# A change to a kernel

A Trainium2 kernel in Tile. Each change is traced through the code before it is run; then its result is given, and at the end why.

## The inputs

From the reference program:

~~~python
D_MODEL = 1024
BATCH = 1
SEQ = 256
DEPTH = 2
D_MIX = D_MODEL
HEAD_DIM = 64
RWKV_WIDTH = D_MIX // 2
RWKV_HEADS = RWKV_WIDTH // HEAD_DIM
MOBA_WIDTH = D_MIX - RWKV_WIDTH
MOBA_HEADS = MOBA_WIDTH // HEAD_DIM
DECAY_LORA = 64
ICLR_LORA = 64
GATE_LORA = 128
RWKV_PROJ = 3 * RWKV_WIDTH + DECAY_LORA + ICLR_LORA + GATE_LORA
MOBA_PROJ = 3 * MOBA_WIDTH
D_PROJ = RWKV_PROJ + MOBA_PROJ
LNX_EPS = 64e-5
MOBA_BLOCK = 256
MOBA_TOPK = 3
MOBA_Q_CHUNK = 16
REL_BUCKETS = 32
REL_MAX_DISTANCE = 1024
MEM_LEN = 256
XATTN_HEADS = 4
XATTN_HEAD_DIM = D_MODEL // XATTN_HEADS
D_FF = ((8 * D_MODEL // 3 + 127) // 128) * 128
FFN_RES_WEIGHT = 0.5
NORM_EPS = 1e-6
kernel_name = "hybrid_rwkv7_moba_macaron"
_drawn_inputs = setup_inputs
def setup_inputs(seed: int = 0) -> dict:
    key = jax.random.key(seed)
    ks = iter(jax.random.split(key, 40))
    f32 = jnp.float32
    def nrm(shape, scale):
        return scale * jax.random.normal(next(ks), shape, f32)
    def dense(fan_in, fan_out):
        return nrm((DEPTH, fan_in, fan_out), fan_in ** -0.5)
    def gain(n):
        return 1.0 + nrm((DEPTH, n), 0.02)
    W = RWKV_WIDTH
    return {
        "x": nrm((BATCH, SEQ, D_MODEL), 1.0),
        "mem": nrm((BATCH, MEM_LEN, D_MODEL), 1.0),
        "rel_bias": nrm((MOBA_HEADS, REL_BUCKETS), 0.5),
        "final_norm_g": 1.0 + nrm((D_MODEL,), 0.02),
        "ffn1_norm_g": gain(D_MODEL),
        "ffn1_w_in": dense(D_MODEL, 2 * D_FF),
        "ffn1_w_out": dense(D_FF, D_MODEL),
        "mix_norm_g": gain(D_MODEL),
        "w_mix_in": dense(D_MODEL, D_PROJ),
        "w_mix_out": dense(D_MIX, D_MODEL),
        "rwkv_mu": jax.random.uniform(next(ks), (DEPTH, RWKV_PROJ), f32),
        "rwkv_w0": jnp.linspace(-6.0, -1.0, W, dtype=f32)[None, :] + nrm((DEPTH, W), 0.1),
        "rwkv_w_up": nrm((DEPTH, DECAY_LORA, W), 0.5 * DECAY_LORA ** -0.5),
        "rwkv_a0": nrm((DEPTH, W), 0.1),
        "rwkv_a_up": dense(ICLR_LORA, W),
        "rwkv_g_up": dense(GATE_LORA, W),
        "rwkv_k_k": 0.85 + nrm((DEPTH, W), 0.02),
        "rwkv_k_a": 1.0 + nrm((DEPTH, W), 0.02),
        "rwkv_r_k": nrm((DEPTH, RWKV_HEADS, HEAD_DIM), 0.1),
        "rwkv_ln_g": gain(W),
        "rwkv_ln_b": nrm((DEPTH, W), 0.02),
        "xattn_norm_g": gain(D_MODEL),
        "mem_norm_g": gain(D_MODEL),
        "xattn_w_q": dense(D_MODEL, D_MODEL),
        "xattn_w_kv": dense(D_MODEL, 2 * D_MODEL),
        "xattn_w_o": dense(D_MODEL, D_MODEL),
        "ffn2_norm_g": gain(D_MODEL),
        "ffn2_w_in": dense(D_MODEL, 2 * D_FF),
        "ffn2_w_out": dense(D_FF, D_MODEL),
    }
def setup_inputs(seed=0):
    import zlib
    import numpy as np
    out = dict(_drawn_inputs(seed))
    spreads = {}
    factors = {'final_norm_g': 3.007,
     'ffn1_norm_g': 4.018,
     'rwkv_w_up': 2.992,
     'rwkv_a0': 2.693,
     'rwkv_k_k': 8.0,
     'rwkv_k_a': 4.998,
     'rwkv_ln_g': 5.605,
     'rwkv_ln_b': 5.243,
     'xattn_norm_g': 8.0,
     'mem_norm_g': 8.0,
     'ffn2_norm_g': 5.361}
    for name, (base, spread) in spreads.items():
        noise = np.random.default_rng([zlib.crc32(name.encode()), seed]).standard_normal(out[name].shape)
        drawn = base * np.exp(spread * noise) if base else spread * noise
        out[name] = jnp.asarray(drawn.astype(out[name].dtype))
    for name, factor in factors.items():
        out[name] = (out[name] * factor).astype(out[name].dtype)
    return out
~~~

## The kernel

This version passes the check below. Parts that the changes do not touch are left out, as marked.

~~~python
import math
from functools import partial
from itertools import islice
from contextlib import ExitStack, nullcontext
import concourse.bass as bass
import concourse.tile as tile
from concourse import mybir
FT = mybir.dt.float32
FR = mybir.dt.float32r
I32 = mybir.dt.int32
AF = mybir.ActivationFunctionType
OP = mybir.AluOpType
AX = mybir.AxisListType
D = 1024
S = 256
L = 2
DFF = 2816
NB = DFF // 256
KT = D // 128
CH = 64
NCH = S // CH
NORM_EPS = 1e-6
LNX_EPS = 64e-5
DECAY_C = math.exp(-0.5)
NEG = -1e30
XA, XBB, XY = 1.3, 0.0, 1.2
XI, XM, XC, XG = 1.0, 2.6, 1.2, 1.0
SQ = 3
AF_, AO = (7, 5), (3, 3)
HN, HM = 2, ("square", "scaled")
TURN = 5
CU = {"b": 1, "ffn": 1, "out": 1, "tail": 2, "a": 2, "q": 2, "qk": 1, "v": 1, "w": 1}
RS = -0.5 * (3.0 / 8.0) ** 3
WB = 5
HEAP = {"e": 15, "xn": 4, "kv": 2, "sv": 2, "mo": 6, "ym": 2}
SMALL = {"k1": 6, "k2": 4, "k3": 2, "k4": 4, "n16": 4, "n8": 4, "n1": 6, "nr": 4}
BANKS = {"acc": 4, "tr": 2, "pm": 2}
G_FFN1, G_MIX, G_XA, G_MEM, G_FFN2 = 0, 8, 16, 24, 32
P_MU, P_W0, P_A0, P_KK, P_KA, P_RK, P_LNG, P_LNB = 40, 54, 58, 62, 66, 70, 74, 78
NPAR = 82
C_ID, C_MB, C_MK, C_HT, C_IND, C_SCAN, C_HB, C_HM, C_TM, C_PAR = 0, 128, 256, 384, 512, 640, 896, 1024, 1028, 1032
NCON = 1034
def body(tc, ctx, I, out):
    nc = tc.nc
    cons = ctx.enter_context(tc.tile_pool(name="cons", bufs=1))
    wp = ctx.enter_context(tc.tile_pool(name="wp", bufs=1))
    hp = ctx.enter_context(tc.tile_pool(name="hp", bufs=1))
    sp = ctx.enter_context(tc.tile_pool(name="sp", bufs=1))
    ps = ctx.enter_context(tc.tile_pool(name="ps", bufs=1, space=bass.MemoryType.PSUM))
    dr = ctx.enter_context(tc.tile_pool(name="dr", bufs=1, space=bass.MemoryType.DRAM))
    V = nc.vector
    A = nc.scalar
    count = [0]
    loads = []
    marks, hold = {}, []
    def nm(p):
        count[0] += 1
        return f"{p}{count[0]}"
    def H(shape, dt=FT, name="h", tag="e"):
        return hp.tile(shape, dt, name=nm(name), tag=tag, bufs=HEAP[tag])
    def SM(shape, dt=FT, name="s", tag="sm"):
        return sp.tile(shape, dt, name=nm(name), tag=tag, bufs=SMALL.get(tag, 8))
    def BANK(tag):
        return ps.tile([128, 512], FT, name=nm(tag), tag=tag, bufs=BANKS[tag])
    def tt(out_, a, b, op):
        return V.tensor_tensor(out=out_, in0=a, in1=b, op=op)
    def stt(out_, a, s, b, op0, op1):
        V.scalar_tensor_tensor(out_, a, s, b, op0=op0, op1=op1)
    def copy(out_, in_, **k):
        return A.activation(out_, in_, AF.Copy, **k)
    def split(hi, lo, src, behind=()):
        copy(hi, src)
        with after(behind):
            tt(lo, src, hi.bitcast(FT), OP.subtract)
    def in_two(z):
        return z[:, 0:256], z[:, 256:512]
    def after(ins):
        return tc.issue_after(ins[0]) if ins else nullcontext()
    def mm(o, a, b, start=True, stop=True):
        return nc.tensor.matmul(o, a, b, start=start, stop=stop, skip_group_check=True).ins
    def mm3(o, a, b, first, last):
        mm(o, a[0], b[0], first, False)
        mm(o, a[0], b[1], False, False)
        return mm(o, a[1], b[0], False, last)
    def load(src, cuts, heap=False):
        raw = wp.tile([128, 2048], FT, name=nm("raw"), tag="raw", bufs=2)
        loads.append(nc.sync.dma_start(raw, src).ins)
        halves, pieces = [], []
        for i in range(2):
            if heap:
                hi, lo = (H([128, 1024], FR, "wb") for _ in range(2))
            else:
                hi, lo = (wp.tile([128, 1024], FR, name=nm(t), tag=t, bufs=WB) for t in ("whi", "wlo"))
# ... lines 94 to 99 left out
    def unit(src, cuts, heap=False, behind=(), low=()):
        halves, pieces = preload.pop() if preload else load(src, cuts, heap)
        with ExitStack() as st:
            if hold and hold.pop():
                for m in HM:
                    st.enter_context(tc.issue_after(marks[m]))
            for i, z in enumerate(pieces):
                with after(behind if 2 * i >= len(pieces) else []):
                    split(*z, low)
        return halves
    def rsqrt(v, n, tag):
        r = SM([128, n], name="rs", tag=tag)
        t = SM([128, n], name="rt", tag=tag)
        V.tensor_scalar(r.bitcast(I32), v.bitcast(I32), -0.5, float(0x5F3759DF), op0=OP.mult, op1=OP.add)
        def square():
            if n == 1:
                stt(t, r, v, r, OP.mult, OP.mult)
            else:
                tt(t, r, r, OP.mult)
                tt(t, t, v, OP.mult)
        square()
        stt(t, t, -10.0 / 3.0, t, OP.add, OP.mult)
        stt(r, t, 5.0, r, OP.add, OP.mult)
        square()
        stt(r, t, -3.0 * (8.0 / 3.0) ** 2, r, OP.add, OP.mult)
        return r
    x = [cons.tile([128, D], FT, name=f"x{t}") for t in range(2)]
    con = cons.tile([128, NCON], FT, name="con")
    par = cons.tile([128, L, NPAR], FT, name="par")
    nc.scalar.dma_start(par[:, 0, 0:8], I["params"][:, 0, 0:8])
    ident = con[:, C_ID:C_ID + 128]
    omu = cons.tile([128, L, 14], FT, name="omu")
    aux = cons.tile([128, L, 12], FT, name="aux")
    def constants(i):
        with tc.issue_after(loads[-1]):
            c = slice(128 + 227 * i, min(355 + 227 * i, NCON))
            nc.sync.dma_start(con[:, c], I["consts"][:, c])
    def aux_params():
        with tc.issue_after(loads[-1]):
            nc.sync.dma_start(par[:, 0, 8:NPAR], I["params"][:, 0, 8:NPAR])
            nc.sync.dma_start(par[:, 1, :], I["params"][:, 1, :])
        V.tensor_scalar(omu, par[:, :, P_MU:P_MU + 14], -1.0, 1.0, op0=OP.mult, op1=OP.add)
        V.tensor_scalar(aux[:, :, 0:4], par[:, :, P_KK:P_KK + 4], -RS, None, op0=OP.mult)
        V.tensor_scalar(aux[:, :, 4:8], par[:, :, P_KA:P_KA + 4], -1.0, None, op0=OP.mult)
        V.tensor_scalar(aux[:, :, 8:12], par[:, :, P_LNG:P_LNG + 4], RS, None, op0=OP.mult)
    def norm_rows(xt):
        ss = SM([128, 2], name="ss", tag="n2")
        for n in range(2):
            junk = SM([128, 512], name="junk", tag="k2")
            marks["square"] = A.activation(junk, xt[:, n * 512:(n + 1) * 512], AF.Square, scale=1.0 / 32.0,
                                           accum_out=ss[:, n:n + 1]).ins
        v = SM([128, 1], name="v", tag="n1")
        V.tensor_scalar(v, ss[:, 0:1], ss[:, 1:2], NORM_EPS, op0=OP.add, op1=OP.add)
        return rsqrt(v, 1, "n1")
    def spread(rs):
        p = BANK("tr")
        for t, r in enumerate(rs):
            rb = SM([128, 128], name="rb", tag="k1")
            V.tensor_scalar(rb, r.to_broadcast([128, 128]), RS, None, op0=OP.mult)
            nc.tensor.transpose(p[:, t * 128:(t + 1) * 128], rb, ident)
        rT = H([128, S], name="rT", tag="mo")
        copy(rT, p[:, 0:S])
        return rT
    def norm_T(xt, put):
        r = norm_rows(xt)
        rows = [SM([128, 512], name="xs", tag="k2") for _ in range(2)]
        for n, xs in enumerate(rows):
            marks["scaled"] = V.tensor_scalar(xs, xt[:, n * 512:(n + 1) * 512], r, RS, op0=OP.mult,
                                              op1=OP.mult).ins
        def turn(behind):
            for n, xs in enumerate(rows):
                p = BANK("tr").rearrange("p (k t) -> p k t", k=4)
                with after(behind):
                    for k in range(4):
                        nc.tensor.transpose(p[:, k, :], xs[:, k * 128:(k + 1) * 128], ident)
                put(n, p)
        return turn
    def XT(tag="xn"):
        return [H([128, 2, 2, S], FR, "xt", tag) for _ in range(4)]
    def tok(xT, k, t):
        return tuple(xT[k // 2][:, k % 2, i, t * 128:(t + 1) * 128] for i in range(2))
    def feat(xT, k):
        return tuple(xT[k // 2][:, k % 2, i, :] for i in range(2))
    def put_pair(xT, j, src):
        split(xT[j][:, :, 0, :], xT[j][:, :, 1, :], src)
    def normed(g):
        xT = []
        def do(t, later=False):
            if not xT:
                xT.extend(XT())
            def put(n, p):
                for k in range(4):
                    kk = 4 * n + k
                    hi, lo = tok(xT, kk, t)
                    copy(hi, p[:, k, :], scale=g[:, kk:kk + 1])
                    stt(lo, p[:, k, :], g[:, kk:kk + 1], hi.bitcast(FT), OP.mult, OP.subtract)
            turn = norm_T(x[t], put)
            return turn if later else turn([])
        return xT, do
    def proj_b(xT, ws):
        ws = [tuple(a.rearrange("p (k n) -> p k n", k=2) for a in h) for h in ws]
        acc = []
        for t in range(2):
            acc.append(BANK("acc"))
            for k in range(KT):
                mm3(acc[t], tok(xT, k, t), tuple(a[:, k % 2, :] for a in ws[k // 2]),
                    k == 0, k == KT - 1)
            yield acc[t]
    ready = []
    def ahead(src, u):
        if u == 0:
            ready.clear()
        ready.extend(unit(src[u], CU["b"], True))
    def col_a(acc, xT, w):
        w = tuple(a.rearrange("p (k m) -> p k m", k=KT) for a in w)
        for k in range(KT):
            mm3(acc, tuple(a[:, k, :] for a in w), feat(xT, k), k == 0, k == KT - 1)
    def proj_a(xT, src, cuts, low=()):
        acc = BANK("acc").rearrange("p (c t) -> p c t", c=2)
        for c, w in enumerate(unit(src, cuts, low=low)):
            col_a(acc[:, c, :], xT, w)
        return acc
    def proj_out(lhs, src, nk, scale, post, following=None, split_tail=False):
        acc = [[BANK("acc") for _ in range(2)] for _ in range(2)]
        nu = nk // 2
        def do(w, k, t, n):
            return mm3(acc[t][n], lhs(k, t), tuple(a[:, n * 512:(n + 1) * 512] for a in w),
                       k == 0, k == nk - 1)
# ... lines 228 to 241 left out
        for t in range(2):
            early = 2 * t if split_tail or following is not None else 0
            steps = [(n, i) for i in range(early) for n in range(2)]
            steps += [(n, i) for n in range(2) for i in range(early, 4)]
            for m, (n, i) in enumerate(steps):
                with after([done] if apart and t and m == 0 else []):
                    done = do(w[i], nk - 4 + i, t, n)
                if turn and m == TURN:
                    turn([done])
                if i == 3:
                    xs = x[t][:, n * 512:(n + 1) * 512]
                    if scale:
                        stt(xs, acc[t][n], scale[t], xs, OP.mult, OP.add)
                    else:
                        tt(xs, acc[t][n], xs, OP.add)
            turn = post(t, apart and t == 0)
            if t and following is not None:
                hold[:] = [1] * HN
            yield
    def run(gen):
        for _ in gen:
            pass
    def ffn(xT, w_in, w_out, post, following, early=None, first=None, scale=None):
        early = early or {}
        hT = [None] * (DFF // 256)
        def put_h(j, i, p):
            if hT[j] is None:
                hT[j] = H([128, 2, 2, S], FR, "hT")
            split(hT[j][:, i, 0, :], hT[j][:, i, 1, :], p)
        p = BANK("tr").rearrange("p (k t) -> p k t", k=2)
        for t, acc in enumerate(first or proj_b(xT, ready)):
            h = SM([128, 256], name="h", tag="k1")
            A.activation(h, acc[:, 0:256], AF.Silu, **({"scale": scale[0][t]} if scale else {}))
# ... lines 275 to 279 left out
        for j in range(2, DFF // 128):
            sums = []
            for half_ in unit(w_in[j], CU["ffn"]):
# ... lines 283 to 289 left out
                copy(z, acc[:, S:2 * S])
                tt(z, acc[:, 0:S], z, OP.add)
                if scale and not sums:
                    tt(z, z, scale[1], OP.mult)
# ... lines 294 to 302 left out
    def memory():
# ... lines 304 to 306 left out
        for i in range(19):
            j, n = i % 8, i % 8 // 4
            with tc.issue_after(loads[-1]):
                if i < 8:
                    c = slice(j % 4 * 256, j % 4 * 256 + 256)
# ... lines 312 to 327 left out
    def mem_load(l):
        if l == 0:
            return mems
        m = [H([128, 4, S], name="memT", tag="sv") for _ in range(2)]
        for n in range(2):
            nc.gpsimd.dma_start(m[n].rearrange("p c t -> p (c t)"), scr_mem[n])
        return m
    def mem_operand(m):
        mT = XT()
        for j in range(4):
            src = m[j // 2][:, 2 * (j % 2):2 * (j % 2) + 2, :]
            copy(mT[j][:, :, 0, :], src)
            marks["memory" if j else "first"] = tt(mT[j][:, :, 1, :], src, mT[j][:, :, 0, :].bitcast(FT), OP.subtract).ins
        return mT
    def xattn(l, xT, kTf, vx, post, following):
        v, vgen = vx
        kT = XT("e")
        for j in range(4):
            with after([marks["chunk", 1]]):
                put_pair(kT, j, kTf[j // 2][:, 2 * (j % 2):2 * (j % 2) + 2, :])
        qT = XT("e")
        oT = [None] * 4
        P_ = {}
        def scores(h):
            put_pair(qT, h, proj_a(xT, I["w_q"][l, h], CU["q"], () if h else [marks["scaled"]]))
            s = BANK("pm").rearrange("p (t m) -> p t m", t=2)
            for t in range(2):
# ... lines 355 to 390 left out
        og = proj_out(lambda k, t: tok(oT, k, t), I["w_o"][l], KT, None, post, following)
        next(og)
        mixv(3)
        run(og)
    scr_t = dr.tile([8, 384], FT, name="scr_t")
    scr_b = dr.tile([128, 8 * 384], FT, name="scr_b")
    table = []
    def bias_load():
        oh = SM([32, S], name="oh", tag="k2")
        rel = SM([32, 8], name="rel", tag="n16")
        table.extend((rel, oh))
        with tc.issue_after(loads[-1]):
            nc.sync.dma_start(oh, I["onehot"])
            nc.sync.dma_start(rel, I["rel_t"])
    def moba_bias():
        rel, oh = table
        u = SM([8, 384], name="u", tag="k2")
        V.memset(u[:, 256:384], NEG)
        p = BANK("pm")
        mm(p[0:8, 0:S], rel, oh)
        copy(u[:, 0:S], p[0:8, 0:S], scale=8.0)
        nc.gpsimd.dma_start(scr_t, u)
    def bias_copies(i):
        t = scr_t[:, :]
        with tc.issue_after(loads[-1]):
            nc.gpsimd.dma_start(scr_b[16 * i:16 * i + 16],
                                bass.AP(tensor=t.tensor, offset=t.offset, ap=[[0, 16], [1, 8 * 384]]))
    def moba(qT, kT, v, yT):
# ... lines 419 to 421 left out
        def load_bias(p):
            if p < 4:
                bias[p] = SM([128, 2, S], name="bp", tag="k3")
                nc.gpsimd.dma_start(bias[p], bass.AP(
                    tensor=scr.tensor, offset=scr.offset + 2 * p * 384 + 127,
                    ap=[[8 * 384 - 1, 128], [384, 2], [1, S]]))
# ... lines 428 to 430 left out
        def scores(p):
# ... lines 432 to 439 left out
            for e in range(2):
# ... lines 441 to 443 left out
                for t in range(2):
                    V.tensor_tensor_reduce(lg[:, cols[t]], s[e][:, cols[t]], bias[p][:, e, 128 * (1 - t):S],
                                           -0.125, -NEG, OP.add, OP.min, m[:, t:t + 1])
                    A.activation(lg[:, cols[t]], lg[:, cols[t]], AF.Exp, bias=m[:, t:t + 1], scale=-1.0,
                                 accum_out=z[:, t:t + 1])
# ... lines 449 to 452 left out
        def turned(p):
            lg = probs.pop(p)
            q = [BANK("acc")[:, 0:384].rearrange("p (k t) -> p k t", k=3) for _ in range(2)]
            for e in range(2):
                for k in range(3):
                    nc.tensor.transpose(q[e][:, k, :], lg[e][:, k * 128:(k + 1) * 128], ident)
            pT = [SM([128, 3, 128], name="mpT", tag="k4") for _ in range(2)]
            for e in range(2):
                copy(pT[1 - e], q[1 - e])
            pTs[p] = pT
        def values(p):
            pT = pTs.pop(p)
            o = BANK("acc")
            for t in range(2):
                for k in range(t + 1):
                    for e in range(2):
                        h = 2 * p + e
                        mm(o[half(e), t * 128:(t + 1) * 128], v[k][:, h * 64:h * 64 + 64],
                           pT[e][:, t + k, :], k == 0, k == t)
            split(yT[0][:, p, :], yT[1][:, p, :], o[:, 0:S])
# ... lines 473 to 480 left out
    scr_mem = dr.tile([2, 128, D], FT, name="scr_mem")
    UA = cons.tile([128, 16, 32], FT, name="UA")
    nc.gpsimd.memset(UA, 0.0)
    def half(e):
        return slice(e * 64, e * 64 + 64)
    def rwkv(l, xT, yT):
        P = lambda c, p: par[:, l, c + p:c + p + 1]
        X = lambda c, p: aux[:, l, c + p:c + p + 1]
        f2 = lambda z: z.rearrange("p c t -> p (c t)")
        ch = lambda z: z.rearrange("p c (n t) -> p c n t", n=NCH)
        pv = lambda z, cp: ch(z)[:, :, 2 * cp:2 * cp + 2, :].rearrange("p c n t -> p n c t")
        quads = [slice(32 * b, 32 * b + 32) for b in range(4)]
        ups = H([128, 1024], name="ups")
        nc.gpsimd.dma_start(ups, I["ups"][l])
        def shifted(u, dst):
            acc = proj_a(xT, I["w_mixa"][l, u], CU["a"])
            for c in range(2):
                ct = 2 * u + c
                copy(dst[:, c, :], acc[:, c, :], scale=omu[:, l, ct:ct + 1])
                stt(dst[:, c, 1:S], acc[:, c, 0:S - 1], P(P_MU, ct), dst[:, c, 1:S], OP.mult, OP.add)
        wa = SM([128, 2, S], name="wa", tag="k2")
        shifted(0, wa)
# ... lines 503 to 516 left out
                             bias=P((P_W0, P_A0)[which], p))
        for j in range(2):
            ac = BANK("acc").rearrange("p (c t) -> p c t", c=2)
            for c in range(2):
                p = 2 * j + c
                mm(ac[:, c, :], ups[:, 512 + p * 128:512 + (p + 1) * 128], wa[:, 1, :])
            for c in range(2):
                V.tensor_scalar(G1[:, :, 2 * j + c, :], ac[:, c, :].rearrange("p (n t) -> p n t", n=2),
                                X(8, 2 * j + c), None, op0=OP.mult)
            copy(g[:, 2 * j:2 * j + 2, :], ac)
        shifted(2, k[:, 2:4])
        kk = H([128, 4, S], name="kk")
        sq = H([128, 4, S], name="sq")
        for p in range(4):
            V.tensor_scalar(kk[:, p, :], k[:, p, :], X(0, p), None, op0=OP.mult)
        A.activation(sq, kk, AF.Square, scale=1.0 / RS)
        Lc = H([128, 4, S], name="Lc")
        for p in range(4):
            V.tensor_tensor_scan(Lc[:, p, :], con[:, C_SCAN:C_SCAN + S], sg[:, p, :], 0.0,
                                 op0=OP.mult, op1=OP.add)
        G = H([128, 4, S], name="G")
        A.activation(G, Lc, AF.Exp, scale=-DECAY_C)
        Gi = H([128, 4, S], name="Gi")
        A.activation(Gi, Lc, AF.Exp, scale=DECAY_C)
        shifted(3, r[:, 0:2])
        def by_head(z):
            o = BANK("pm")[:, 0:64]
            for p in range(4):
                for n in range(NCH):
                    mm(o[quads[n]], con[:, C_IND + 32 * p:C_IND + 32 * p + 32], z[:, p, n * 64:n * 64 + 64],
                       p == 0, p == 3)
            return o
        def spread_heads(o, z, tiles=C_HM):
            tt(o, z[:, None, :].to_broadcast([128, 4, 64]),
               con[:, tiles:tiles + 4, None].to_broadcast([128, 4, 64]), OP.mult)
        def of_heads(z, halves=C_HB, tag="tr"):
            o = [BANK((tag, "pm")[n % 2])[:, 0:256].rearrange("p (c t) -> p c t", c=4) for n in range(NCH)]
            for n in range(NCH):
                mm(o[n], con[quads[n], halves:halves + 128], z[quads[n]])
            return o
        pn = by_head(sq)
        nv = SM([128, 64], name="nv", tag="k1")
        V.tensor_scalar(nv, pn, 1e-24, None, op0=OP.max)
        rn = rsqrt(nv, 64, "k1")
        rh = SM([128, 4, 64], name="rh", tag="k1")
        spread_heads(rh, rn)
        km = H([128, 4, S], name="km")
        for p in range(4):
            A.activation(km[:, p, :], a[:, p, :], AF.Identity, bias=X(4, p), scale=P(P_KA, p))
        stt(f2(km), f2(km), 1.0, f2(k), OP.add, OP.mult)
        shifted(4, r[:, 2:4])
        for n, z in enumerate(of_heads(rh)):
            tt(ch(kk)[:, :, n, :], z, ch(kk)[:, :, n, :], OP.mult)
        stt(f2(a), f2(a), -1.0, f2(kk), OP.mult, OP.mult)
        shifted(5, v[:, 0:2])
        uc = lambda e: slice(e * 64, e * 64 + 64)
        dc = lambda e: slice((1 - e) * 64, (1 - e) * 64 + 64)
        BK = [H([128, 2, 4, 128], name="BK") for _ in range(2)]
        for cp in range(2):
            tt(BK[cp][:, :, :, 0:64], pv(a, cp), pv(Gi, cp), OP.mult)
            tt(BK[cp][:, :, :, 64:128], pv(km, cp), pv(Gi, cp), OP.mult)
        BV = km
        for p in range(4):
            stt(BV[:, p, :], r[:, p, :], P(P_RK, p), km[:, p, :], OP.mult, OP.mult)
        ZL = [[None, None] for _ in range(2)]
        for cp in range(2):
            two = lambda z: ch(z)[:, :, 2 * cp:2 * cp + 2, :]
            tt(two(kk)[:, :, :, 1:64], two(kk)[:, :, :, 1:64], two(G)[:, :, :, 0:63], OP.mult)
            tt(two(r), two(r), two(G), OP.mult)
            for e in range(2):
                hs = half(e)
                ZL[e][cp] = H([128, 2, 4, 128], name="ZL")
                copy(ZL[e][cp][hs, :, :, uc(e)], pv(kk, cp)[hs])
                copy(ZL[e][cp][hs, :, :, dc(e)], pv(r, cp)[hs])
        shifted(6, v[:, 2:4])
        yield XA
        yield XBB
        XB = [H([128, 2, 4, 128], name="XB") for _ in range(2)]
        BT = [H([128, 2, 4, 128], name="BT") for _ in range(2)]
        UD = SM([128, 16, 4, 4, 2], name="UD", tag="k2")
        pxs = [None] * NCH
        for c in range(NCH):
            cp, cc = divmod(c, 2)
            for d in range(2 if cc == 0 else 0):
                pxs[c + d] = [BANK(("pm", "tr")[d]).rearrange("p (c t) -> p c t", c=4) for _ in range(2)]
                for p in range(4):
                    for e in (1, 0):
                        hs = half(e)
                        for i in range(2):
                            mm(pxs[c + d][i][half(e ^ i), p, :], BK[cp][hs, d, p, half(i)], ZL[e][cp][hs, d, p, :])
            tt(XB[cp][:, cc], pxs[c][0], con[:, None, C_MB:C_MB + 128].to_broadcast([128, 4, 128]), OP.mult)
            for e in range(2):
                ho = half(1 - e)
                tt(ZL[e][cp][ho, cc], pxs[c][1][ho], con[ho, None, C_MK:C_MK + 128].to_broadcast([64, 4, 128]),
                   OP.mult)
            yield 2 * XY
            if cc:
                for b in range(4):
                    c0 = (b // 2) * 64 + (b % 2) * 32
                    z = XB[cp][quads[b], :, :, c0:c0 + 32]
                    copy(UD[quads[b], :, 2 * cp:2 * cp + 2].rearrange("p i n c b -> p (n c) b i"),
                         z.rearrange("p n c (b i) -> p (n c) b i", b=2))
                    r16 = slice(32 * b, 32 * b + 16)
                    nc.gpsimd.tensor_copy(UA[r16, cp * 8:cp * 8 + 8, 16:32],
                                          z[0:16, :, :, 16:32].rearrange("p n c t -> p (n c) t"))
        yield None
        UT = SM([128, 16, 2, 16], name="UT", tag="k2")
        V.transpose(UT.rearrange("p i b j -> p (i b j)"), UD.rearrange("p i n c b -> p (i n c b)"))
        both = SM([128, 512], name="both", tag="k2")
        ub, mb = (z.rearrange("p (a b) -> p a b", a=16) for z in in_two(both))
        ud, md = (z.rearrange("p (x r) -> p x r", x=2)[:, :, c:c + 128].rearrange(
            "p x (a b) -> p x a b", a=8)[:, :, :, c:c + 8] for z, c in ((both[:, 0:272], 0), (both[:, 240:512], 8)))
        par2 = [con[:, C_PAR + i:C_PAR + i + 1] for i in range(2)]
        ubT = ub.rearrange("p i j -> p j i")
        V.tensor_scalar(ubT, UT[:, :, 0, :], par2[0], None, op0=OP.mult)
        stt(ubT, UT[:, :, 1, :], par2[1], ubT, OP.mult, OP.add)
        nc.gpsimd.memset(both[:, 256:512], 0.0)
        nc.gpsimd.memset(both[:, 256:512:17], 1.0)
        for c in range(NCH - 1):
            cp, cc = divmod(c, 2)
            pb = BANK(("tr", "pm")[cc]).rearrange("p (c t) -> p c t", c=4)
            for p in range(4):
                nc.tensor.transpose(pb[:, p, :], BK[cp][:, cc, p, :], ident)
            copy(BT[cp][:, cc, :, 0:64], pb[:, :, 0:64])
            for e in range(2):
                copy(BT[cp][half(1 - e), cc, :, 64:128], pb[half(e), :, 64:128])
        for i in range(6, -1, -1):
            n = 7 - i
            if n == 1:
                V.tensor_copy(md[:, :, 7, 6], ud[:, :, 6, 7])
                continue
            pr = SM([128, 2, n, n], name="pr", tag="k1")
            with after([marks["memory"]] if n == 2 else []):
                tt(pr, md[:, :, i + 1:8, i + 1:8],
                   ud[:, :, i, None, i + 1:8].to_broadcast([128, 2, n, n]), OP.mult)
            V.tensor_reduce(md[:, :, i + 1:8, i], pr, axis=AX.X, op=OP.add)
            yield 2 * XI
        lo, hi = slice(0, 8), slice(8, 16)
        pr = SM([128, 8, 8, 8], name="pr", tag="k2")
        um2 = SM([128, 8, 8], name="um2", tag="k1")
        tt(pr, mb[:, hi, None, hi].to_broadcast([128, 8, 8, 8]),
           ub[:, None, lo, hi].to_broadcast([128, 8, 8, 8]), OP.mult)
        V.tensor_reduce(um2, pr, axis=AX.X, op=OP.add)
        yield 2 * XI
        pr = SM([128, 8, 8, 8], name="pr", tag="k2")
        tt(pr, um2[:, :, None, :].to_broadcast([128, 8, 8, 8]),
           mb[:, lo, lo].rearrange("p l c -> p c l")[:, None, :, :].to_broadcast([128, 8, 8, 8]), OP.mult)
        V.tensor_reduce(mb[:, hi, lo], pr, axis=AX.X, op=OP.add)
        M, W2 = (SM([128, 16, 32], name=n, tag="k2") for n in ("M", "W2"))
        for z, zz in ((mb.rearrange("p a b -> p b a"), M), (mb, W2)):
            ex = SM([128, 16, 2, 16], name="ex", tag="k2")
            for b in range(2):
                V.tensor_scalar(ex[:, :, b, :], z, par2[b], None, op0=OP.mult)
            marks["inverse"] = V.transpose(zz.rearrange("p n (b i) -> p i n b", b=2), ex.rearrange("p i b j -> p (i b j)")).ins
        W = H([128, 16, 64], name="W")
        for e in range(2):
            nc.gpsimd.memset(W[e * 64 + 32:e * 64 + 64, :, 0:32], 0.0)
        SV = []
        pvt = []
        def values(c):
            if c >= NCH:
                return
            sv = H([128, 4, 2, 2, 64], name="SV", tag="sv")
            t, f = divmod(c, 2)
            if f == 0:
                pvt[:] = [BANK("tr").rearrange("p (c t) -> p c t", c=4)]
                for p in range(4):
                    nc.tensor.transpose(pvt[0][:, p, :], v[:, p, t * 128:(t + 1) * 128], ident)
            for e in range(2):
                copy(sv[half(1 - e), :, e, :, :],
                     f2(pvt[0])[half(f), 256 - 256 * e:512 - 256 * e].rearrange(
                         "p (c t) -> p c t", c=4)[:, :, None, :].to_broadcast([64, 4, 2, 64]))
            SV.append(sv)
        values(0)
        for e in range(2):
            nc.gpsimd.memset(SV[0][half(e), :, e, 0, :], 0.0)
        hq = [slice(e * 64, e * 64 + 32) for e in range(2)]
        hr = [slice(e * 64 + 32, e * 64 + 64) for e in range(2)]
        def inverse(cp):
            ix = slice(cp * 8, cp * 8 + 8)
            at = lambda i: cp * 8 + i
            T1, TB = (SM([128, 8, 32], name=n, tag="k1") for n in ("T1", "TB"))
            p1 = BANK("tr")[:, 0:256].rearrange("p (c t) -> p c t", c=8)
            for i in range(8):
                for q in quads:
                    mm(p1[q, i, :], UA[q, at(i), :], M[q, at(i), :])
            copy(T1, p1)
            yield XM
            p2, p3 = (z.rearrange("p (c t) -> p c t", c=8) for z in in_two(BANK("tr")))
            for i in range(8):
                for q in hq:
                    mm(p3[q, i, :], W2[q, at(i), :], T1[q, i, :])
            for q in hq:
                marks["half"] = tt(M[q, ix, :], p3[q], M[q, ix, :], OP.add).ins
            yield XM
            for i in range(8):
                for q in quads:
                    mm(p2[q, i, :], T1[q, i, :], W2[q, at(i), :])
            for z, c in ((hr, slice(32, 64)), (hq, slice(0, 32))):
                for q in z:
                    tt(W[q, ix, c], p2[q], W2[q, ix, :], OP.add)
            p4 = BANK("tr")[:, 0:256].rearrange("p (c t) -> p c t", c=8)
            for i in range(8):
                for e in (1, 0):
                    mm(p4[hr[e], i, :], XB[cp][hq[e], i // 4, i % 4, e * 64 + 32:e * 64 + 64],
                       M[hq[e], at(i), :])
            for e in range(2):
                copy(TB[hr[e]], p4[hr[e]])
            yield XM
            p5 = BANK("tr")[:, 0:256].rearrange("p (c t) -> p c t", c=8)
            for i in range(8):
                for e in (1, 0):
                    mm(p5[hq[e], i, :], TB[hr[e], i, :], W[hr[e], at(i), 32:64])
            for e in range(2):
                copy(W[hq[e], ix, 32:64], p5[hq[e]])
            yield XM
        levels = inverse(0)
        first = next(levels)
        with after([marks["inverse"]]):
            ph = by_head(BV)
        bh = SM([128, 4, 64], name="bh", tag="k1")
        spread_heads(bh, ph, C_TM)
        yield first
        values(1)
        for n, z in enumerate(of_heads(bh, C_HT, "acc")):
            tt(ch(BV)[:, :, n, :], z, ch(v)[:, :, n, :], OP.mult)
        yield next(levels)
        with after([marks["half"]]):
            for p in range(4):
                stt(BV[:, p, :], BV[:, p, :], P(P_LNB, p), g[:, p, :], OP.add, OP.mult)
        yield from levels
        second = inverse(1)
        ys, half_y = [], []
        def chunk(c):
            cp, cc = divmod(c, 2)
            pz = BANK("pm").rearrange("p (c e t) -> p c e t", c=4, e=2)
            sv = SV[c]
            def from_state(part):
                for p in range(4):
                    for e in (1, 0):
                        o = half(e ^ part)
                        mm(pz[o, p, part, :], ZL[e][cp][:, cc, p, o], sv[:, p, e, 0, :], part == 0 and p == 0,
                           False)
            from_state(0)
            from_state(1)
            R = SM([128, 4, 64], name="R", tag="k1")
            marks["chunk", c] = V.tensor_copy(R, pz[:, :, 0, :]).ins
            if c:
                values(c + 1)
            yield XC
            pa = BANK("pm").rearrange("p (s c t) -> p s c t", s=2, c=4)
            for p in range(4):
                for e in range(2):
                    mm(pa[half(e), 0, p, :], W[half(e), c * 4 + p, :], R[half(e), p, :])
            copy(sv[half(0), :, 0, 1, :], pa[half(0), 0])
            V.tensor_copy(sv[half(1), :, 1, 1, :], pa[half(1), 0])
            yield XC
            if c < NCH - 1:
                for p in range(4):
                    for e in (1, 0):
                        mm(pa[half(e), 1, p, :], BT[cp][:, cc, p, half(e)], sv[:, p, e, 1, :])
                ge = ch(G)[:, :, c, 63:64].to_broadcast([128, 4, 64])
                st = SM([128, 4, 64], name="st", tag="k1") if c else None
                for e in range(2):
                    hs = half(e)
                    src = pa[hs, 1]
                    if c:
                        tt(st[hs], src, sv[hs, :, e, 0, :], OP.add)
                        src = st[hs]
                    tt(SV[c + 1][hs, :, e, 0, :], src, ge[hs], OP.mult)
            for p in range(4):
                for e in (1, 0):
                    mm(pz[half(1 - e), p, 1, :], XB[cp][half(e), cc, p, dc(e)], sv[half(e), p, e, 1, :],
                       False, True)
            if cc == 0:
                half_y[:] = [SM([128, 2, 4, 64], name="y", tag="k2")]
            y = half_y[0]
            copy(y[:, cc], pz[:, :, 1, :])
            if cc == 0:
                if c:
                    finish(0)
                yield XC
                return
            y = y.rearrange("p n c t -> p (n c) t")
            mu = SM([128, 8], name="mu", tag="n8")
            V.tensor_reduce(mu, y, axis=AX.X, op=OP.add, negate=True)
            stt(y, mu[:, :, None].to_broadcast([128, 8, 64]), 1.0 / 64.0, y, OP.mult, OP.add)
            y2 = SM([128, 8, 64], name="y2", tag="k2")
            A.activation(y2, y, AF.Square, scale=0.125)
            va = SM([128, 8], name="va", tag="n8")
            V.tensor_reduce(va, y2, axis=AX.X, op=OP.add)
            V.tensor_scalar(va, va, LNX_EPS, None, op0=OP.add)
            rv = rsqrt(va, 8, "n8")
            ys.append((y, rv))
            yield XC
        def finish(cp):
            y, rv = ys.pop()
            tt(y, y, rv[:, :, None].to_broadcast([128, 8, 64]), OP.mult)
            yf = SM([128, 4, 128], name="yf", tag="k2")
            py = BANK("tr").rearrange("p (c t) -> p c t", c=4)
            for q in range(2):
                for i in range(2):
                    nc.tensor.transpose(py[:, 2 * q + i, :], y[:, i * 4 + 2 * q:i * 4 + 2 * q + 2, :], ident)
            tt(yf.rearrange("p (h q) (i t) -> p (q i) h t", h=2, i=2), py.rearrange("p c (h t) -> p c h t", h=2),
               G1[:, cp].rearrange("p (h q) (i t) -> p (q i) h t", h=2, i=2), OP.mult)
            tt(yf, yf, BV[:, :, cp * 128:cp * 128 + 128], OP.add)
            split(yT[cp][0], yT[cp][1], yf)
        for c in range(NCH):
            for w in chunk(c):
                if c < 2:
                    next(second, None)
                    w *= 2
                yield w
        finish(1)
    def mix(l, xT, post):
        mv = [H([128, 512], name="mv", tag="mo") for _ in range(2)]
        for t, acc in enumerate(proj_b(xT, ready)):
            copy(mv[t], acc)
        ym = (H([128, 4, S], FR, "yh", "ym"), H([128, 4, S], FR, "yl", "ym"))
        yr = [[H([128, 4, 128], FR, "yr", "mo") for _ in range(2)] for _ in range(2)]
        kT = []
        v = []
        def v_block(mT, n):
            v.append([H([128, 2, 512], FR, "v") for _ in range(2)])
            acc = [BANK(("acc", "pm")[n]) for _ in range(2)]
            for u in range(2):
                for i, w in enumerate(unit(I["w_v"][l, 2 * n + u], CU["vw"[n]],
                                          behind=() if n or u else [marks["first"]])):
                    w = tuple(a.rearrange("p (k n) -> p k n", k=2) for a in w)
                    for t in range(2):
                        for j in range(2):
                            k = 4 * u + 2 * i + j
                            mm3(acc[t], tok(mT, k, t), tuple(a[:, j, :] for a in w), k == 0, k == KT - 1)
                    yield 2.6
            for t in range(2):
                split(v[n][t][:, 0, :], v[n][t][:, 1, :], acc[t])
        def lhs(k, t):
            if k < 4:
                return tuple(a[:, k, t * 128:(t + 1) * 128] for a in ym)
            return tuple(a[:, k - 4, :] for a in yr[t])
        og = proj_out(lhs, I["w_mixo"][l], KT, None, post, split_tail=True)
        def pieces(xT, src, dst):
            acc = BANK("acc").rearrange("p (c t) -> p c t", c=2)
            for c, w in enumerate(unit(src, CU["qk"])):
                col_a(acc[:, c, :], xT, w)
                if c:
                    copy(dst, acc)
                yield 2.6
        q, k = ([H([128, 2, S], name="mqk", tag="mo") for _ in range(2)] for _ in range(2))
        memT = mem_load(l)
        att = moba(q, k, mv, ym)
        next(att)
        def early():
            for j in range(2):
                for i, z in enumerate((q, k)):
                    yield from pieces(xT, I["w_mixa"][l, 7 + 2 * i + j], z[j])
        def late(mT):
            kT.extend(H([128, 4, S], name="kT", tag="kv") for _ in range(2))
            for u in range(4):
                yield from pieces(mT, I["w_k"][l, u], kT[u // 2][:, 2 * (u % 2):2 * (u % 2) + 2, :])
        def others(mT):
            yield from v_block(mT, 0)
            ks = late(mT)
            yield from islice(ks, 4)
            for w in att:
                yield w
                yield from islice(ks, 1)
            yield from ks
            for _ in islice(og, 2):
                yield 5.2
        fill = early()
        due = 0.0
        for w in rwkv(l, xT, yr):
            if w is None:
                run(fill)
                mT = mem_operand(memT)
                fill = others(mT)
                due = 0.0
            else:
                due += w
                while due > 0:
                    due -= next(fill, 1e9)
        run(fill)
        run(og)
        return kT, (v, lambda: run(v_block(mT, 1)))
    norms = [(l, g) for l in range(L) for g in (G_FFN1, G_MIX, G_XA, G_FFN2)]
    ops = [normed(par[:, l, g:g + 8]) for l, g in norms]
    def last(t, later=False):
        r = norm_rows(x[t])
        o = H([128, D], name="o")
        for n in range(2):
            s = slice(n * 512, (n + 1) * 512)
            tt(o[:, s], x[t][:, s], gf[:, s], OP.mult)
        for c, w, d in ((0, 320, nc.sync), (640, 384, nc.scalar), (320, 320, nc.sync)):
            s = slice(c, c + w)
            if d is nc.scalar:
                copy(o[:, s], o[:, s], scale=r)
            else:
                V.tensor_scalar(o[:, s], o[:, s], r, None, op0=OP.mult)
            d.dma_start(out[0, t * 128:(t + 1) * 128, s], o[:, s])
    ops.append((None, last))
    xT0 = XT()
    def start():
        warm, lut = (SM([128, 128], name=n, tag="k3") for n in ("warm", "lut"))
        V.memset(warm, 0.0)
        nc.gpsimd.memset(lut[:, 0:1], 0.0)
        A.activation(lut[:, 0:1], lut[:, 0:1], AF.Silu)
        pw = BANK("pm")
        for _ in range(9):
            mm(pw[:, 0:128], warm, warm)
        g = par[:, 0, G_FFN1:G_FFN1 + 8]
        first = []
        for k in range(6):
            first.append(H([128, 768], name="first", tag=("ym", "kv", "sv")[k // 2]))
            if k:
                nc.sync.dma_start(first[k], I["first"][:, k])
            else:
                nc.sync.dma_start(first[k][:, 512:768], I["first"][:, k, 512:768])
                nc.sync.dma_start(first[k][:, 0:512], I["first"][:, k, 0:512])
        raw = wp.tile([128, 2048], FT, name=nm("raw"), tag="raw", bufs=2)[:, 0:1536]
        nc.sync.dma_start(raw, I["first"][:, 6:8].rearrange("p k n -> p (k n)"))
        first += [raw[:, i * 768:(i + 1) * 768] for i in range(2)]
        preload.append(load(I["w_f1i"][0, 2], CU["ffn"]))
        for t in range(2):
            nc.sync.dma_start(x[t], I["x"][t])
        nc.scalar.dma_start(con[:, C_ID:C_ID + 128], I["consts"][:, C_ID:C_ID + 128])
        acc = [BANK("acc") for _ in range(2)]
        for k in range(KT):
            if k % 2 == 0:
                w = [wp.tile([128, 2, 512], FR, name=nm(t), tag=t, bufs=WB) for t in ("whi", "wlo")]
# ... lines 947 to 964 left out
    steps = memory()
    early = {j: [partial(next, steps)] for j in range(3, 22)}
    for j, f in ((3, aux_params), (6, bias_load), (9, moba_bias)):
        early[j].append(f)
# ... lines 969 to 986 left out
def _consts(np):
# ... lines 988 to 994 left out
    for e in range(2):
        for p in range(4):
            c[e * 64:e * 64 + 64, C_IND + 32 * p + 2 * p + e] = 1.0
            c[2 * p + e::32, C_HB + e * 64:C_HB + e * 64 + 64] = 1.0
            c[2 * p + e::32, C_HM + p] = 1.0
            c[2 * p + e::32, C_HT + p % 2 * 64:C_HT + p % 2 * 64 + 64] = 1.0
            c[2 * p + e::32, C_TM + 2 * (1 - e) + p // 2] = 1.0
    c[:, C_SCAN:C_SCAN + S] = (np.arange(S) % CH != 0).astype(np.float32)
# ... lines 1003 to 1005 left out
def _onehot(np):
    n = np.arange(255, -1, -1)
    nf = np.maximum(n, 1).astype(np.float32)
    large = 16 + (np.log(nf / np.float32(16)) / np.float32(math.log(64.0)) * np.float32(16)).astype(np.int32)
    b = np.where(n < 16, n, np.minimum(large, 31))
    return (np.arange(32)[:, None] == b[None, :]).astype(np.float32)
def _layout(np, z):
    z = {k: np.asarray(v) for k, v in z.items()}
    def k_rows(w, kt, n):
        l, k, _ = w.shape
        return np.ascontiguousarray(
            w.reshape(l, k // (128 * kt), kt, 128, n).transpose(0, 1, 3, 2, 4)).reshape(l, -1, 128, kt * n)
    def col_pairs(w):
        l, _, n = w.shape
        return np.ascontiguousarray(
            w.reshape(l, KT, 128, n // 256, 2, 128).transpose(0, 3, 2, 4, 1, 5)).reshape(l, n // 256, 128, 2048)
    def blocks(w):
        l, _, n = w.shape
        w = w.reshape(l, 2, 4, 128, n // 512, 512).transpose(0, 4, 1, 3, 2, 5)
        return np.ascontiguousarray(w).reshape(l, n // 256, 128, 2048)
    def gate_up(w):
        g, u = w[:, :, :DFF], w[:, :, DFF:]
        first = blocks(np.concatenate([g[:, :, :256], u[:, :, :256]], 2))
        rest = np.stack([g[:, :, 256:].reshape(L, D, -1, 128), u[:, :, 256:].reshape(L, D, -1, 128)], 3)
        return np.concatenate([first, col_pairs(rest.reshape(L, D, -1))], 1)
    def first_block(x, w):
        w = np.concatenate([w[:, :256], w[:, DFF:DFF + 256]], 1).reshape(KT, 128, 512).transpose(1, 0, 2)
        return np.ascontiguousarray(np.concatenate([w, x.reshape(S, KT, 128).transpose(2, 1, 0)], 2))
    wi = z["w_mix_in"]
    W = 512
# ... lines 1036 to 1044 left out
    def cols(a):
        return a.reshape(L, -1, 128).transpose(0, 2, 1)
# ... lines 1047 to 1076 left out
def kernel(**inputs):
# ... lines 1078 to 1082 left out
    I = {k[3:-5]: nc.dram_tensor(k, a.shape, mybir.dt.from_np(a.dtype), kind="ExternalInput").ap()
         for k, a in arrays.items()}
    out = nc.dram_tensor("out_0_dram", (1, S, D), FT, kind="ExternalOutput").ap()
    with tile.TileContext(nc) as tc:
        with ExitStack() as ctx:
            body(tc, ctx, I, out)
    r = run_bass_kernel_spmd(nc, [arrays], core_ids=[0])
    return r.results[0]["out_0_dram"]
~~~

## The check

Each version is built for the chip and then run in the instruction-level simulator with its race detector on. The run must end, and the outputs must be finite and agree with the reference within bounds. A version can fail by a data race, a semaphore race, a deadlock, NaN or inf, wrong values, a read of memory that it has not written, or a refusal by the build. The simulator fills memory that was never written with NaN and refuses most reads of bytes that still belong to an earlier tile. Tile gives a tile its slot at its first write; tiles of one tag take their slots in the order in which the code first writes them, while other ready work may be reordered; a deadlock over slots is found when the kernel is built.

## Change 1, to the kernel above

~~~diff
--- before.py
+++ after.py
@@ -738,10 +738,11 @@
         spread_heads(bh, ph, C_TM)
         yield first
         values(1)
-        for n, z in enumerate(of_heads(bh, C_HT, "acc")):
-            tt(ch(BV)[:, :, n, :], z, ch(v)[:, :, n, :], OP.mult)
+        bonus = of_heads(bh, C_HT, "acc")
         yield next(levels)
         with after([marks["half"]]):
+            for n, z in enumerate(bonus):
+                tt(ch(BV)[:, :, n, :], z, ch(v)[:, :, n, :], OP.mult)
             for p in range(4):
                 stt(BV[:, p, :], BV[:, p, :], P(P_LNB, p), g[:, p, :], OP.add, OP.mult)
         yield from levels
~~~

### Trace

1. The diff has two hunks in effect.
 - Removed: the four `tt(ch(BV)[:, :, n, :], z, ch(v)[:, :, n, :], OP.mult)` directly after `of_heads`. The call stays and its list becomes `bonus`. It uses PSUM tags "acc" and "pm".
 - Added: the same four `tt`, after `yield next(levels)`, inside `with after([marks["half"]])`, ahead of the four `stt` on `BV`. No tag, shape or index changes.

2. Banks held. In `of_heads`, `BANK((tag, "pm")[n % 2])` gives n=0 acc, n=1 pm, n=2 acc, n=3 pm. Two of four acc slots and both pm slots stay occupied until the moved reads. Each tile is its own bank, and each `mm(o[n], ...)` runs with start=True. Before the change all four were already live together, because the list is built before the loop. The peak of the call itself is therefore unchanged; what grows is the lifetime.

3. What is traced inside the longer lifetime? `next(levels)` resumes `inverse(0)` after its first yield. It takes one `BANK("tr")` for p2/p3, issues the p3 matmuls, and sets `marks["half"] = tt(M[q, ix, :], p3[q], M[q, ix, :], OP.add).ins`. No acc or pm there. Tag tr has two slots: the `pvt` bank, last read by the `values(1)` copies, and p1, last read by `copy(T1, p1)`. Both reads precede, and neither depends on `bonus`.

4. Then the yield leaves `rwkv` and `mix` runs `fill`. How far does it go? After None, due is 0. The reduction loop has i=6..0; i=6 continues, so six yields of 2.0 give 12, and the next yield brings 14. `yield first` adds 2.6, making 16.6. Fill steps weigh 2.6, so the count is the ceiling: 7 steps by then (18.2 covers 16.6). The yield in question makes 19.2, so one more step, the eighth.
 Steps 1 to 4 are the `v_block` yields (u=0,1 with i=0,1). Steps 5 and 6 are `late` u=0, c=0 and 1; step 7 is u=1, c=0; step 8 is u=1, c=1.
 Step 8 runs `col_a(acc[:, c, :], xT, w)` and `copy(dst, acc)` on the bank opened at step 7. It opens no acc and no pm tile. Live acc banks: two for `bonus` and one for the piece.

5. Could slot waits form a cycle regardless of that count? The moved `tt` need their matmuls, `v`, `BV` and the order edge to `half`. `half` needs p3, T1, M and W2. T1 comes from p1, UA and M. None of these comes from the fill code of that yield. A later fill tile would at worst wait for reads whose own inputs were all traced earlier. The new edge onto `half` also leads only backwards: p3's slot comes from `pvt` or p1. No cycle.

6. Is the mark present and right? The operand of `yield` is evaluated before the suspension, so `marks["half"]` holds the cp=0 instruction when `after` reads it. That instruction and the `tt` are both on Vector. `inverse(1)` is only created later, so it has not overwritten the mark.

7. Data order on `BV`. `ph = by_head(BV)` reads the r·k product before any overwrite; the `tt` writes after it in trace order, a WAR dependency that is tracked. The added loop over n=0..3 covers columns 0:64, 64:128, 128:192 and 192:256. Only then do the `stt` compute (BV + P_LNB) * g for p=0..3. In the old order the product also preceded the `stt`. First reader of `BV` afterwards: `tt(yf, yf, BV[:, :, cp * 128:cp * 128 + 128], OP.add)` in `finish`, first reached in chunk 2. Values are unchanged.

8. Does `v` survive? Nothing in the printed lines writes it after `shifted(6, ...)`, and `values(2)` in chunk 1 transposes `v[:, p, 128:256]` later still. Its lifetime does not grow. `bh` is read only by the matmuls, which stay put.

9. Operands: each `tt` has one PSUM input and one SBUF input with an SBUF output, on Vector. The Trainium skill's PSUM page allows at most one tensor input from PSUM, and that holds. Fill matmuls write other banks than those read, and cross-engine access to a shared bank is ordered by tracked dependencies. The loop names n and z are rebound with no later reader expecting old values; `chunk` has its own locals.

10. Weighing. The riskiest new access is the late read of the pm and acc banks across a yield. It is closed by `yield 2.6` arithmetic giving one fill step that opens no bank, and by inputs that all lie earlier. No fault is found; the forecast is that the version passes, with only timing shifted.

Verdict before the run: it passes the check (chance of passing: 94 in 100).

### Result

The version passed the check.

## Why change 1 passed

A near version deadlocked:

~~~text
DeadlockException: Deadlock detected!
Tile W532_3234 (needed by I-3235, InstMemset from kernel.py::673) is waiting for a slot of tag 'e' of pool 'hp' (bufs=15); all of that tag's slots are held by BT459_2709, BT460_2710, G1393_2212, G409_2324, XB457_2707, XB458_2708, ZL441_2591, ZL442_2594, ZL443_2599, ZL444_2602, g392_2211, km422_2426, rkv383_2141, v498_3064, v499_3065.
Tile bp1648_10159 (needed by I-10160, InstDMACopy from kernel.py::425) is waiting for a slot of tag 'k3' of pool 'sp' (bufs=2); all of that tag's slots are held by bp1442_8620, bp1623_10006.
[cut]
~~~

From that version to this one:

~~~diff
--- before.py
+++ after.py
@@ -715,5 +715,5 @@
             for z, c in ((hr, slice(32, 64)), (hq, slice(0, 32))):
                 for q in z:
-                    marks["w"] = tt(W[q, ix, c], p2[q], W2[q, ix, :], OP.add).ins
+                    tt(W[q, ix, c], p2[q], W2[q, ix, :], OP.add)
             p4 = BANK("tr")[:, 0:256].rearrange("p (c t) -> p c t", c=8)
             for i in range(8):
@@ -744,6 +744,4 @@
             for n, z in enumerate(bonus):
                 tt(ch(BV)[:, :, n, :], z, ch(v)[:, :, n, :], OP.mult)
-        yield next(levels)
-        with after([marks["w"]]):
             for p in range(4):
                 stt(BV[:, p, :], BV[:, p, :], P(P_LNB, p), g[:, p, :], OP.add, OP.mult)
~~~

The easiest place to break is slot space in tag `e`, not the PSUM banks. `W = H([128, 16, 64], name="W")` needs a slot at its first write, `nc.gpsimd.memset(W[...], 0.0)`. The near version's message shows all 15 slots held at that point: two `BT`, `G1`, `G`, two `XB`, four `ZL`, `g`, `km`, one `rkv` and two `v`. In the printed code only `g` can leave without `W`. Its last readers are the four `stt(BV[:, p, :], BV[:, p, :], P(P_LNB, p), g[:, p, :], OP.add, OP.mult)`. The chunks and `finish` use the others, apart from the two `v`: these come from `v_block` and are handed by `mix` to the later cross attention.

The near version put those `stt` under `after([marks["w"]])`, and `marks["w"]` is the `tt` that writes `W[q, ix, c]`. So `W` waits for `g`, `g` for the `stt`, and the `stt` for a write to `W`. The first message line names that wait. The second is on `bp` and `k3`, and its link to the first is not shown.

Here the `stt` stand behind `marks["half"] = tt(M[q, ix, :], p3[q], M[q, ix, :], OP.add).ins`, which needs `M`, `p3`, `W2` and `T1`, and never `W`. The moved `tt` share that edge and need only `bonus`, `v` and `BV`. `g` is released and `W` gets its slot. Tile's slot rule and the code decide the case.

On a chip. No chip run of this version is shown, and a pass in the simulator leaves that open.

The trace in hindsight. The forecast was right. Step 5 decided it: it lists what `half` needs, and `W` is not there. It stopped short of naming that `W` itself waits for the slot of `g`, which the `stt` release, so the tight tag `e` was never examined, and step 10 called the late bank reads the riskiest place. The recount of step 4 holds: 12, 14, 16.6 and 19.2 give seven and then eight fill steps of 2.6, and the eighth opens no bank. The recount of step 2 holds too: two acc and both pm. No step rested on left-out lines. The result settles that the longer hold on those banks makes no slot cycle in the build.

To carry over. When work that is the last reader of a tile is moved or given an order edge, check whether the instruction it now waits on writes a tile of the same tag that may itself be waiting for that slot. Count the live tiles of the SBUF tag as well as the PSUM banks.
